# A change to a kernel

A Trainium2 kernel in raw Bass. Each change is traced through the code before it is run; then its result is given, and at the end why.

## The inputs

From the reference program:

~~~python
D_MODEL = 2048
BATCH = 1
SEQ = 256
DEPTH = 2
GRID_W = 64
CTX_LEN = 256
D_MIX = D_MODEL
SGU_WIDTH = D_MIX // 2
SGU_GROUPS = 8
SGU_GROUP_DIM = SGU_WIDTH // SGU_GROUPS
CHUNK = 128
ATTN_WIDTH = D_MIX - SGU_WIDTH
HEAD_DIM = 128
N_Q_HEADS = ATTN_WIDTH // HEAD_DIM
N_KV_HEADS = 2
KV_WIDTH = N_KV_HEADS * HEAD_DIM
Q_BLOCK = 128
ROPE_THETA = 10000.0
EPS = 1e-6
SPLIT_POINTS = (
    SGU_WIDTH,
    2 * SGU_WIDTH,
    3 * SGU_WIDTH,
    3 * SGU_WIDTH + ATTN_WIDTH,
    3 * SGU_WIDTH + ATTN_WIDTH + KV_WIDTH,
    3 * SGU_WIDTH + ATTN_WIDTH + 2 * KV_WIDTH,
)
KV_START = SPLIT_POINTS[3]
KV_END = SPLIT_POINTS[5]
D_IN = SPLIT_POINTS[5] + ATTN_WIDTH
CHUNK_2 = 64
N_EVEN = (DEPTH + 1) // 2
N_ODD = DEPTH // 2
ROPE_THETA_2 = 500000.0
NORM_EPS = 1e-5
A_HEADS = 8
A_HEAD_DIM = 128
A_ROPE_DIM = A_HEAD_DIM // 4
A_NOPE_DIM = A_HEAD_DIM - A_ROPE_DIM
A_V_DIM = 128
A_WIDTH = A_HEADS * A_V_DIM
A_Q_RANK = 512
A_KV_RANK = 256
IDX_HEADS = 16
IDX_DIM = 64
def setup_inputs(seed=0):
    out = dict(first_inputs(seed))
    for name, value in second_inputs(seed + 1).items():
        if name != "x":
            out[name + "_2"] = value
    return out
def setup_inputs(seed=0):
    import zlib
    import numpy as np
    out = dict(_drawn_inputs(seed))
    spreads = {}
    factors = {'ctx': 2.713,
     'norm_w': 3.719,
     'b_mod': 3.207,
     'b_sgu': 5.991,
     'v_norm_w': 7.041,
     'q_norm_w': 8.0,
     'k_norm_w': 8.0,
     'norm_xattn_2': 8.0,
     'norm_mem_2': 8.0,
     'final_norm_2': 23.643,
     'dsa_cq_norm_2': 3.555,
     'dsa_ckv_norm_2': 8.0,
     'dsa_kidx_norm_2': 3.547,
     'rwkv_w2_2': 3.675,
     'rwkv_a0_2': 3.6,
     'rwkv_k_k_2': 117.491,
     'rwkv_k_a_2': 17.704,
     'rwkv_ln_w_2': 25.082,
     'rwkv_ln_b_2': 28.987,
     's5_lam_re_2': 64.0,
     's5_lam_im_2': 22.176,
     's5_log_dt_2': 25.2,
     's5_b_re_2': 30.728,
     's5_b_im_2': 31.28,
     's5_c_re_2': 30.744,
     's5_c_im_2': 31.008,
     's5_b_glu_2': 200.0,
     'norm_ffn_2': 8.0,
     's5_w_glu_2': 38.224,
     'odd_w_in_2': 8.0,
     'odd_w_out_2': 8.0,
     's5_d_2': 8.0}
    for name, (base, spread) in spreads.items():
        noise = np.random.default_rng([zlib.crc32(name.encode()), seed]).standard_normal(out[name].shape)
        drawn = base * np.exp(spread * noise) if base else spread * noise
        out[name] = jnp.asarray(drawn.astype(out[name].dtype))
    for name, factor in factors.items():
        out[name] = (out[name] * factor).astype(out[name].dtype)
    return out
~~~

## The kernel

This version passes the check below. Parts that the changes do not touch are left out, as marked.

~~~python
from contextlib import ExitStack, contextmanager
from collections import defaultdict
import numpy as np
import concourse.bass as bass
from concourse import mybir
from concourse.alu_op_type import AluOpType as ALU
ACT = mybir.ActivationFunctionType
AX = mybir.AxisListType.X
F32 = mybir.dt.float32
F32R = mybir.dt.float32r
I32 = mybir.dt.int32
P = 128
# ... lines 13 to 16 left out
CH = 512
RING = 8
KS = 2
HD = 128
B1_COLS, B1_HALF = 5632, 1024
# ... lines 22 to 24 left out
RC = 32
# ... lines 26 to 39 left out
        self.e, self.sem, self.own = e, sem, own
# ... lines 41 to 43 left out
        return v if self.i is None or name not in self.slopes else self.i * self.slopes[name] + v
    def inc(self, ins, name=None):
        name = name or self.own
        ins.then_inc(self.sem(name), 1)
        self.cnt[name] += 1
        self.last = (name, self.cnt[name])
        return ins
    def sync(self):
        self.e.wait_ge(self.sem(self.last[0]), self.at(*self.last))
    def need(self, name, k=1):
        self.seen[name] += k
        self.e.wait_ge(self.sem(name), self.at(name, self.seen[name]))
    def flag(self, name):
        self.sync()
        self.e.nop().then_inc(self.sem(name), 1)
        self.cnt[name] += 1
    @contextmanager
    def loop(self, n, slopes):
        before = {k: self.cnt[k] + self.seen[k] for k in slopes}
# ... lines 63 to 78 left out
    def __init__(self, name, w, k, cols, tiles, owner, lead=0, split=True, unroll=False):
        self.name, self.w, self.tiles, self.owner, self.split = name, w, tiles, owner, split
# ... lines 81 to 106 left out
def two_blocks(nc, I, out, stop=None, dbg=None, dump=()):
    ctx = ExitStack()
    with ctx:
        sems = {}
        def sem(name):
            if name not in sems:
                sems[name] = ctx.enter_context(nc.semaphore(name))
            return sems[name]
# ... lines 115 to 132 left out
        rope = sb("rope", [P, 2, TT, HD])
# ... lines 134 to 140 left out
        qk_w = sb("qk_w", [P, 2, 2, HD])
# ... lines 142 to 149 left out
        stat = sb("stat", [P, 80])
        stat2 = sb("stat2", [P, 80])
        att_s = sb("att_s", [P, 16])
        stage = sb("stage", [P, 2, CH])
        prob = sb("prob", [P, 2, CH])
        prob_t = sb("prob_t", [P, 2, 4, P])
        cond = stage[:, 1, 0:2 * KT]
        angle = stage[:, 0, 0:256].rearrange("p (a b) -> p a b", b=64)
        trig = sb("trig", [P, 2, 48])
        mod_s = prob_t[:, :, :, :].rearrange("p a b c -> p a (b c)")
# ... lines 160 to 169 left out
        q_d = dram("q_d", (2 * SEQ, B1_HALF))
        def shaped(v, *shape):
            if len(shape) == 1:
                return v
            names = "abcd"[:len(shape)]
            return v.rearrange(f"p ({' '.join(names)}) -> p {' '.join(names)}", **dict(zip(names[1:], shape[1:])))
        def view(off, *shape):
            return shaped(big[:, off:off + int(np.prod(shape))], *shape)
        def pair(off, *shape):
            n = int(np.prod(shape))
            hi, lo = pairs[off, n]
            return Pair(shaped(hi[:, :], *shape), shaped(lo[:, :], *shape), view(off + n, *shape))
        x4_in = view(0, 4, D)
        x4_b1 = view(16384, 4, D)
        feat4 = pair(0, KT, 4 * P)
        xn4 = [[view(16384 + D * t, D) for t in range(4)],
               [view(24576 + D * t if t < 2 else 16384 + D * t, D) for t in range(4)]]
        mixes = [view(16384, 4, D), view(20480, 2, D)]
        vb = view(24576, 4, B1_HALF)
        qbs = [view(0, 4, B1_HALF), view(26624, 2, B1_HALF)]
        kvb = view(28672, 4, 512)
# ... lines 191 to 198 stand in the diff
        x4 = view(0, TT, D)
        feat = pair(4096, KT, SEQ)
        hid_t = pair(12288, FFN // 2 // P, SEQ)
        HID = [stage, prob]
        xn2 = view(16384, TT, D)
        memb = view(20480, TT, D)
        C1 = {"norm_w0": 0, "norm_w1": 16, "norm_mix0": 32, "norm_mix1": 48, "norm_xattn0": 64, "norm_xattn1": 80,
              "norm_mem0": 96, "norm_mem1": 112}
        C2 = {"norm_ffn0": 0, "norm_ffn1": 16, "s5_d": 32, "s5_b_glu": 48,
              "b_sgu0": 64, "b_sgu1": 72, "cq": 80}
        ROWS2 = 84
        CONSTS, ROWS = 15, 2 + len(C1) + len(C2)
        def col(name, n=KT):
            t, at = (cols1, C1[name]) if name in C1 else (cols2, C2[name])
            return t[:, at:at + n]
        def mod_col(layer, cond, part):
            at = ((layer * 2 + cond) * 2 + part) * KT
            return modc[:, at:at + KT]
        W = lambda name, i=None: I[name] if i is None else I[name][i]
# ... lines 218 to 226 left out
        for l in range(2):
# ... lines 228 to 239 left out
            g.append(Gemm(f"kv{l}", W("w_in", l), D, chunks(4096, 4608), 4, "act_free"))
            g.append(Gemm(f"zb{l}", W("w_in", l), D, chunks(4608, 5632), t, "act_free"))
            b1_items[l] += [("kv", g[-2], 0), ("zb", g[-1], 0, l)]
# ... lines 243 to 272 left out
        def b1_units(layer):
            units, mix = [], mixes[layer]
            for t in ([0, 1, 2, 3] if layer == 0 else [0, 1]):
                keys = [0, 1, 2, 3] if t < 2 else [2, 3]
                for h in range(8):
                    units.append(dict(
                        q=q_t[:, h, t * P:(t + 1) * P], k=k_t[:, h // 4, keys[0] * P:(keys[-1] + 1) * P],
                        v=[kvb[:, j, 256 + (h // 4) * HD:256 + (h // 4 + 1) * HD] for j in keys],
                        out=mix[:, t, B1_HALF + h * HD:B1_HALF + (h + 1) * HD], gated=True, bias=None))
# ... lines 282 to 288 left out
        def xat_units():
            return [dict(q=xa_qt[:, h, t * P:(t + 1) * P], k=xa_kt[:, h, :],
                         v=[xa_kv[:, j, 512 + h * HD:512 + (h + 1) * HD] for j in range(TT)],
                         out=xa_o[:, t, h * HD:(h + 1) * HD], gated=False, bias=None)
# ... lines 293 to 303 left out
        d_uk = view(6144, 2, 8, HD)
# ... lines 305 to 316 left out
        def dsa_units():
            return [dict(q=d_qt[:, h, t * P:(t + 1) * P], k=d_kt[:, h, :],
                         v=[d_v[:, j, h * HD:(h + 1) * HD] for j in range(TT)],
                         out=ya[:, t, h * HD:(h + 1) * HD], gated=False, bias=d_bias[:, t, :])
# ... lines 321 to 344 left out
        w_o = stage
# ... lines 346 to 366 left out
        def _(sp):
# ... lines 368 to 370 left out
            def load(g, w_cols, s, slot):
                kt = g.chunk_slots()[s]
                src = g.w[s * KS * P:(s * KS + kt) * P, :].rearrange("(q p) n -> p q n", p=P)
                n0, width = w_cols
                sp.dma_start(ring[:, slot, 1, 0:kt, 0:width], src[:, :, bass.ds(n0, width)]) \
# ... lines 376 to 420 left out
        def _(pool):
            L = Eng(pool, sem, "pool_step")
            def dma(dst, src, name):
                with nc.allow_non_contiguous_dma(reason="small constant"):
                    pool.dma_start(dst, src).then_inc(sem(name), 16)
            def row(src, n):
                return src.rearrange("(o n) -> o n", o=1).to_broadcast([P, n])
# ... lines 428 to 435 left out
            dma(invf[:, :], row(I["const_invf"], 24), "consts")
            dma(frame[:, :], row(I["start_frame_2"], 1), "consts")
            for l in range(2):
                dma(qk_w[:, l, 0], row(I["q_norm_w"][l], HD), "consts")
                dma(qk_w[:, l, 1], row(I["k_norm_w"][l], HD), "consts")
            dma(x4_in[:, 0:2], I["x"][0].rearrange("(t p) d -> p t d", p=P), "x_in")
            dma(x4_in[:, 2:4], I["ctx"][0].rearrange("(t p) d -> p t d", p=P), "x_in")
            for l in range(2):
                if f"b1_{l}" not in stages:
                    continue
                if l == 0:
                    for n, item in enumerate(b1_items[0]):
                        if item[0] == "mod" and MODS[item[1]][1] >= 8:
                            ml, mc = MODS[item[1]]
                            L.need("gate_chunk")
                            for j in range(4):
                                dma(g_d[ml, j][:, (mc - 8) * CH:(mc - 7) * CH], mod_s[32 * j:32 * j + 2, item[1] % 2], f"g_out{item[1] % 2}")
                        if item[0] == "in" and item[2] >= 6:
                            c = item[2] - 6
# ... lines 455 to 471 stand in the diff
                    L.need("mix_turned")
                    dma(x4_b1[:, 0:2], I["x"][0].rearrange("(t p) d -> p t d", p=P), "gate_in")
                    dma(x4_b1[:, 2:4], I["ctx"][0].rearrange("(t p) d -> p t d", p=P), "gate_in")
            if "even" in stages:
                L.need("x_norm_even")
                dma(x_d.rearrange("(t p) d -> p t d", p=P), x4_b1[:, 0:2], "x_out")
                pool.wait_ge(sem("x_out"), 16)
                L.need("even_h")
                dma(d_ckw, row(I["dsa_ckv_norm_2"][0], 256), "dsa_in")
                dma(d_kiw, row(I["dsa_kidx_norm_2"][0], 64), "dsa_in")
                L.need("uk_zero")
                for rt in range(2):
                    dma(d_uk[:, rt, :, 32:128], I["dsa_w_uk_2"][0][rt * P:(rt + 1) * P], "dsa_in")
                L.need("dsa_done")
                L.need("shift_zero")
                for t in range(TT):
                    dma(w_sh[1:P, t], hb[0:P - 1, t, A_COLS:], "shift_in")
                dma(w_sh[0:1, 1], hb[P - 1:P, 0, A_COLS:], "shift_in")
                for j, name in enumerate(("w0", "a0", "k_k", "k_a")):
                    dma(w_row[:, j], row(I[f"rwkv_{name}_2"][0], B_W), "rwkv_in")
                dma(w_row[:, 4], row(I["rwkv_r_k_2"][0].rearrange("h d -> (h d)"), B_W), "rwkv_in")
                dma(w_w2[0:64, 0], I["rwkv_w2_2"][0], "rwkv_in")
                dma(w_w2[0:64, 1], I["rwkv_a2_2"][0], "rwkv_in")
                for half, (c0, cw) in enumerate(((0, 2048), (2048, 1312))):
                    dma(w_mu[half], row(I["rwkv_mu_2"][0, c0:c0 + cw], cw), "mu_in")
                    if half == 0:
                        L.need("mu_used")
                for t in range(TT):
                    L.need("arbk_ready")
# ... lines 501 to 504 left out
                L.need("rows_done")
                dma(w_g2a[:, 0], I["rwkv_g2_2"][0, 0:P], "g2_in")
                dma(w_g2a[0:32, 1], I["rwkv_g2_2"][0, P:160], "g2_in")
                for c in range(NRC):
                    L.need("a_ready")
# ... lines 510 to 515 left out
                L.need("solved")
# ... lines 517 to 529 left out
                for c in range(NRC):
                    L.need("o_ready")
# ... lines 532 to 540 left out
                dma(w_ln[:, 0], row(I["rwkv_ln_w_2"][0], B_W), "o_in")
                dma(w_ln[:, 1], row(I["rwkv_ln_b_2"][0], B_W), "o_in")
                L.need("rwkv_done")
                dma(x4, x_d.rearrange("(t p) d -> p t d", p=P), "x_back")
            for l in range(2):
                if l == 1 and "odd" in stages:
                    L.need("lr_free")
                    for s, d in ((I["s5_lam_re_2"], s_lr[0:64, 0]), (I["s5_lam_im_2"], s_lr[0:64, 1])):
                        dma(d, s[0].rearrange("(r g) p -> r (g p)", g=2), "lam_in")
                    dma(s_ld, row(I["s5_log_dt_2"][0], P), "lam_in")
                    L.need("s5_free")
# ... lines 552 to 555 left out
                    L.need("x_norm_odd")
                    dma(x_d.rearrange("(t p) d -> p t d", p=P), x4, "x_out")
                    pool.wait_ge(sem("x_out"), 32)
                    L.need("s5_done")
                    dma(x4, x_d.rearrange("(t p) d -> p t d", p=P), "x_back")
                if f"xat{l}" in stages:
                    L.need("mem_free")
                    dma(memb, I["mem_2"][0].rearrange("(t p) d -> p t d", p=P), "mem_in")
            if "final" in stages:
                L.need("fin_free")
                dma(view(8192, D), row(I["final_norm_2"], D), "fin_in")
                for t in range(TT):
                    L.need("y_ready")
# ... lines 569 to 571 left out
        def _(pe):
# ... lines 573 to 660 left out
            def turn(blocks, freed="tp_free"):
# ... lines 662 to 667 left out
                for j, b in enumerate(blocks):
# ... lines 669 to 679 left out
            def attend(units):
                n = len(units)
                score_at, turned = {}, {}
                for i in range(n + 2):
# ... lines 684 to 688 left out
                    if 0 <= i - 1 < n:
# ... lines 690 to 695 left out
                        turned[i - 1] = turn([prob[:, (i - 1) % 2, j * P:(j + 1) * P] for j in range(len(u["v"]))], "prob_turned")
                    if i >= 2:
# ... lines 698 to 700 left out
                        for j, v in enumerate(u["v"]):
                            mm = pe.matmul(bank[:, 0:HD], prob_t[:, (i - 2) % 2, j, :], v,
# ... lines 703 to 708 left out
            def project(item):
                if item[0] == "rows":
# ... lines 711 to 713 left out
                kind, n = item[0:2]
# ... lines 715 to 720 left out
                        bank = begin("dve_free")
                        for k in range(4):
                            mm = pe.matmul(bank[:, 2 * k:2 * k + 2], mod_s[:, n % 2, k * P:(k + 1) * P], sel[:, :],
                                           start=True, stop=True)
                        E.inc(mm, "cols_full")
                else:
                    gemm(n, feat_lhs(feat4))
            if "load" in stages:
                pe.wait_ge(sem("cond_in"), 48)
                turn([rows_c[0:32, :]])
            if "mod" in stages:
                E.need("silu_ready")
                for item in mod_items:
                    project(item)
            def block1(l):
                g_out = gemms[f"b1_{l}"][-1]
                mix, qb = mixes[l], qbs[l]
                turn_all(lambda t: xn4[l][t], 4, D)
                E.need("feat_ready")
# ... lines 740 to 746 stand in the diff
                for t in range(tiles):
                    E.need("vn_ready")
                    for half in range(2):
                        bank = begin("dve_free")
                        for j in range(4):
                            g = half * 4 + j
                            mm = pe.matmul(bank[:, j * P:(j + 1) * P], sgu_t[:, g, :], vb[:, t, g * P:(g + 1) * P],
                                           start=True, stop=True)
                        E.inc(mm, "unit_full")
                for t in range(4):
                    E.need("qk_ready")
                    if t < tiles:
                        for h in (0, 4):
                            turn([qb[:, t, (h + j) * HD:(h + j + 1) * HD] for j in range(4)])
                    turn([kvb[:, t, j * HD:(j + 1) * HD] for j in range(2)])
                E.need("qkt_ready")
                attend(b1_units(l))
                turn_all(lambda t: mix[:, t, :], tiles, D)
                pe.wait_ge(sem("g8_in"), 16 * (l + 1))
# ... lines 766 to 771 left out
                gemm(g_out, feat_lhs(feat4))
            def even():
                g_in, g_uq, g_qi, g_uv, g_out = gemms["even"]
# ... lines 775 to 813 left out
                gemm(g_out, feat_lhs(feat_e))
            def rwkv():
# ... lines 816 to 860 left out
                ts = [slice(0, RC), slice(64, 64 + RC)]
# ... lines 862 to 870 left out
                for c in range(NRC):
# ... lines 872 to 877 left out
                    heads("dve_free", lambda hp, o: state(hp, o, 0) + [(w_G[c % 2][ts[o], hp, 0, :], kbv[ts[o], 1, hp, :])])
                    E.need("z_ready")
                    heads("dve_free", lambda hp, o: [(w_tt[ts[o], c * 8 + hp, :], w_z[ts[o], hp * 64:hp * 64 + 64])], at=RC)
# ... lines 881 to 931 left out
            def odd():
                g_in, g_glu, g_out = gemms["odd"]
# ... lines 934 to 949 left out
                for b in range(NB + 1):
                    if b < NB:
                        ts = slice(b * S5_STEP, (b + 1) * S5_STEP)
                        for k0 in range(0, KT, per_bank // 2):
                            banks = [begin("act_free") for _ in range(4)]
                            for j in range(4):
                                rows = slice(32 * j, 32 * j + 32)
                                for n in range(per_bank):
                                    k, ri = k0 + n // 2, n % 2
                                    mm = pe.matmul(banks[j][:, n * S5_STEP:(n + 1) * S5_STEP],
                                                   s_B[rows, k, ri, :], s_ut[rows, k, ts], start=True, stop=True)
# ... lines 961 to 981 left out
                gemm(g_out, feat_lhs(s_zs))
# ... lines 983 to 997 left out
        def _(act):
# ... lines 999 to 1046 left out
            def evac(g, fn, **kw):
                def empty(c, i):
                    n0, width = g.cols[c][0] - g.cols[0][0], g.cols[c][1]
                    if not isinstance(i, int):
                        n0 = i * (g.body * CH) + n0
                    for t in range(g.tiles):
                        fn(c, bass.ds(n0, width), t, take("gemm_full")[:, 0:width])
                    if g.name[:2] == "up" and c:
                        hi_parts(TT, CH, lambda t, k, n: hidden(c - 1, i, g.body, t))
                stream(g, empty, **kw)
            def hidden(c, i, body, t):
                at = 4 * c if isinstance(i, int) else i * (4 * body) + 4 * c
                return hid_t.at_reg(at, 4, slice(t * P, (t + 1) * P))
            def hi_parts(tiles, width, dst):
                if isinstance(dst, Pair):
                    d = dst
                    dst = lambda t, k, n: d.at(k, n, slice(t * P, (t + 1) * P))
                for t in range(tiles):
                    for k in range(0, width // P, 4):
                        d_ = dst(t, k, min(4, width // P - k))
                        E.need("raw_ready")
                        E.inc(f(d_.hi, d_.raw, ACT.Copy), "hi_ready")
            def copy_to(dst):
                return lambda c, cs, t, bank: E.inc(f(dst[:, t, cs], bank, ACT.Copy), "act_free")
            def square_sums(src, junk, tiles, eps_col):
                for t in range(tiles):
# ... lines 1073 to 1081 stand in the diff
                for i in range(n + 2):
                    if i < n:
                        u, s = units[i], i % 2
                        E.need("nmax_ready")
                        nk = u["k"].shape[-1]
                        if u["bias"] is None:
                            bank = take("score_full")
                            E.inc(f(prob[:, s, 0:nk], bank[:, 0:nk], ACT.Exp, bias=att_s[:, s:s + 1], scale=HD ** -0.5,
                                    accum_out=att_s[:, 2 + s:3 + s]), "act_free")
                        else:
                            skip("score_full", 1)
                            E.inc(f(prob[:, s, 0:nk], prob[:, s, 0:nk], ACT.Exp, bias=att_s[:, s:s + 1],
                                    accum_out=att_s[:, 2 + s:3 + s]), "p_ready")
                    if 0 <= i - 1 < n:
                        w = len(units[i - 1]["v"]) * P
                        bank, count = prob_turns[turn_n]
                        turn_n += 1
                        act.wait_ge(sem("tp_full"), count)
                        if i >= 3:
                            E.need("pv_full")
                        E.inc(f(prob_t[:, (i - 1) % 2].rearrange("p k t -> p (k t)")[:, 0:w], tp[bank][:, 0:w], ACT.Copy), "prob_turned")
# ... lines 1103 to 1126 left out
            def project(item, to_mix=None):
                if item[0] == "rows":
                    return
                kind, n = item[0:2]
                if kind == "mod":
                    def keep(c, cs, t, bank):
                        if n >= 2:
# ... lines 1134 to 1136 left out
                            else:
                                E.need(f"g_out{n % 2}", 64)
# ... lines 1139 to 1149 left out
                elif kind == "in":
                    evac(n, lambda c, cs, t, bank: to_mix(item[2] + c, cs, t, bank), unroll=True)
                elif kind == "kv":
                    E.need("za_used", 2)
                    evac(n, lambda c, cs, t, bank: E.inc(f(kvb[:, t], bank, ACT.Copy), "act_free"))
                else:
                    evac(n, lambda c, cs, t, bank: E.inc(
                        f(mixes[item[3]][:, t, B1_HALF + c * CH:B1_HALF + (c + 1) * CH], bank, ACT.Silu), "act_free"))
            if "mod" in stages:
                for item in mod_items:
                    project(item)
            def block1(l):
                g_out = gemms[f"b1_{l}"][-1]
                mix, qb, tiles = mixes[l], qbs[l], g_out.tiles
# ... lines 1164 to 1171 left out
                n_q = [0]
                def to_mix(c, cs, t, bank):
                    n0 = c * CH
                    if c < 2:
                        E.inc(f(mix[:, t, n0:n0 + CH], bank, ACT.Gelu_apprx_tanh), "act_free")
                    elif c < 4:
                        E.inc(f(vb[:, t, n0 - 1024:n0 - 1024 + CH], bank, ACT.Gelu_apprx_tanh), "act_free")
                    elif c < 6:
                        if za[0] >= 2:
                            E.need("za_used")
                        E.inc(f(stage[:, za[0] % 2], bank, ACT.Silu), "act_free")
                        E.flag("za_ready")
                        za[0] += 1
                    elif l == 0:
                        if n_q[0] >= 2:
                            E.need(f"q_out{n_q[0] % 2}", 16)
                        E.inc(f(prob[:, n_q[0] % 2], bank, ACT.Copy), "act_free")
                        E.flag("q_chunk")
                        n_q[0] += 1
                    else:
# ... lines 1192 to 1199 stand in the diff
                skip("unit_full", 8)
                stream(g_out)
            def even():
                g_in, g_uq, g_qi, g_uv, g_out = gemms["even"]
                E.need("x_ready")
                square_sums(lambda t: x4_b1[:, t], lambda t: xn_e[:, t], TT, 1)
                hi_parts(TT, D, feat_e)
                def to_hb(c, cs, t, bank):
                    if c == 7 and t == 1:
                        E.need("x_out", 16)
                    E.inc(f(hb[:, t, cs], bank, ACT.Copy), "act_free")
                evac(g_in, to_hb)
                E.flag("even_h")
                root(6)
                evac(g_uq, lambda c, cs, t, bank: E.inc(f(d_q[:, t, c * CH:(c + 1) * CH], bank, ACT.Copy), "act_free"))
                evac(g_qi, lambda c, cs, t, bank: E.inc(f(d_qi[:, t, c * CH:(c + 1) * CH], bank, ACT.Copy), "act_free"))
                evac(g_uv, lambda c, cs, t, bank: E.inc(f(d_v[:, t, c * CH:(c + 1) * CH], bank, ACT.Copy), "act_free"))
                E.flag("dsa_proj")
                for h in range(8):
                    E.inc(f(d_kt[:, h, :], take("unit_full")[:, 0:SEQ], ACT.Copy), "act_free")
# ... lines 1220 to 1223 left out
                slots = [stage[:, 0], stage[:, 1], prob[:, 0], prob[:, 1]]
# ... lines 1225 to 1232 left out
                for t in range(TT):
# ... lines 1234 to 1242 left out
                    root(B_H)
# ... lines 1244 to 1261 left out
                for c in range(NRC):
# ... lines 1263 to 1266 left out
                    for o in range(2):
                        ts = slice(64 * o, 64 * o + RC)
                        E.inc(f(w_o[ts, c % 2], banks[o][ts, :], ACT.Copy), "act_free")
                    E.flag("o_ready")
                root(2 * B_H)
                hi_parts(TT, D, feat_e)
                stream(g_out)
# ... lines 1274 to 1301 left out
            def odd():
                g_in, g_glu, g_out = gemms["odd"]
# ... lines 1304 to 1316 left out
                for b in range(NB + 1):
# ... lines 1318 to 1326 left out
                    if b:
                        ts = slice((b - 1) * S5_STEP, b * S5_STEP)
                        for h, k0 in enumerate(range(0, KT, per_bank)):
                            skip("unit_full", 1)
                            E.need("y_ready_s5")
                            E.inc(f(s_ut[:, k0:k0 + per_bank, ts], stage[:, h].rearrange("p (k t) -> p k t", t=S5_STEP),
# ... lines 1333 to 1344 left out
                stream(g_out)
# ... lines 1346 to 1363 left out
        def _(dve):
            E = Eng(dve, sem, "dve_step")
# ... lines 1366 to 1380 left out
            def tt(out, a, b, op, name=None):
                return E.inc(dve.tensor_tensor(out, a, b, op), name)
            def ts(out, a, s1, s2, op0, op1=None, name=None):
                ins = dve.tensor_scalar(out, a, s1, s2, op0, op1) if op1 is not None else dve.tensor_scalar(out, a, s1, s2, op0)
                return E.inc(ins, name)
            def stt(out, a, s, b, op0, op1, name=None):
                return E.inc(dve.scalar_tensor_tensor(out=out, in0=a, scalar=s, in1=b, op0=op0, op1=op1), name)
            def along(v, n):
                return v.unsqueeze(2).to_broadcast([v.shape[0], v.shape[1], n])
            def over(v, k):
                return v.unsqueeze(1).to_broadcast([v.shape[0], k, v.shape[1]])
            def blocks(v, d):
                return v.rearrange("p (h d) -> p h d", d=d)
            def norm(src, dst, tiles, name="src_ready"):
                E.need("sd_ready")
                E.inc(dve.reciprocal(stat2[:, 0:tiles], stat2[:, 0:tiles]))
                E.sync()
                for t in range(tiles):
                    ts(dst(t), src(t), stat2[:, t:t + 1], None, ALU.mult, name=name)
# ... lines 1400 to 1434 left out
            def turn_split(dst, tiles, width, scale=None, shift=None):
                todo = []
                for t in range(tiles):
                    for k in range(0, width // P, 4):
# ... lines 1439 to 1443 left out
                        else:
                            tt(d.raw, bank, along(scale(t)[:, k:k + n], P), ALU.mult, "dve_step" if shift else "raw_ready")
                        if shift is not None:
                            E.sync()
                            tt(d.raw, d.raw, along(shift(t)[:, k:k + n], P), ALU.add, "raw_ready")
# ... lines 1449 to 1453 left out
            def turn_evac(dst, tiles, width, scale=None, shift=None):
                for t in range(tiles):
                    for k in range(0, width // P, 4):
# ... lines 1457 to 1461 left out
                        else:
                            tt(d, bank, along(scale(t)[:, k:k + n], P), ALU.mult, "tp_free")
                        if shift is not None:
                            E.sync()
                            tt(d, d, along(shift(t)[:, k:k + n], P), ALU.add)
# ... lines 1467 to 1476 left out
            def means(out, src, heads, d, sq):
                tt(sq, src, src, ALU.mult)
                E.sync()
                E.inc(dve.tensor_reduce(out, blocks(sq, d), AX, ALU.add))
            def attend(units):
                nonlocal g_n, t_n
                n = len(units)
                for i in range(n + 2):
                    if i < n:
                        u, s = units[i], i % 2
                        nk = u["k"].shape[-1]
                        if u["bias"] is None:
# ... lines 1489 to 1493 left out
                            ts(att_s[:, s:s + 1], att_s[:, 4 + s:5 + s], -HD ** -0.5, None, ALU.mult, name="nmax_ready")
                        else:
                            bank = take("score_full")
                            stt(prob[:, s, 0:nk], bank[:, 0:nk], HD ** -0.5, u["bias"], ALU.mult, ALU.add, "dve_free")
                            E.sync()
                            E.inc(dve.tensor_reduce(att_s[:, 4 + s:5 + s], prob[:, s, 0:nk], AX, ALU.max))
                            E.sync()
                            ts(att_s[:, s:s + 1], att_s[:, 4 + s:5 + s], -1.0, None, ALU.mult, name="nmax_ready")
                    if 0 <= i - 1 < n:
                        E.need("tp_full")
                        t_n += 1
                        E.inc(dve.reciprocal(att_s[:, 8 + (i - 1) % 4:9 + (i - 1) % 4], att_s[:, 2 + (i - 1) % 2:3 + (i - 1) % 2]))
                    if i >= 2:
# ... lines 1507 to 1509 left out
                        if u["gated"]:
                            stt(u["out"], bank[:, 0:HD], att_s[:, r:r + 1], u["out"], ALU.mult, ALU.mult, "dve_free")
                        else:
                            ts(u["out"], bank[:, 0:HD], att_s[:, r:r + 1], None, ALU.mult, name="dve_free")
                E.sync()
            def wrap(ang, r, rc):
# ... lines 1516 to 1518 left out
                ts(rc, ang, 1.0 / TWO_PI, magic, ALU.mult, ALU.add)
                E.sync()
                ts(rc, rc, -magic, None, ALU.add)
# ... lines 1522 to 1527 left out
                ts(rc, r, TWO_PI / 4, TWO_PI / 2, ALU.add, ALU.is_gt)
                E.sync()
                ts(rc, rc, -TWO_PI, TWO_PI / 4, ALU.mult, ALU.add)
# ... lines 1531 to 1533 left out
                for v in (r, rc):
                    ts(v, v, top, -top, ALU.min, ALU.max)
            if "load" in stages:
# ... lines 1537 to 1545 left out
                E.inc(dve.tensor_copy(stat[:, 0:TT], posi[:, :]))
                E.sync()
                for t in range(TT):
                    ts(angle[:, 2, 24 * t:24 * t + 24], invf[:, :], stat[:, t:t + 1], None, ALU.mult)
# ... lines 1550 to 1553 left out
            def project(item, hook=None):
                nonlocal t_n
                if item[0] == "rows":
# ... lines 1557 to 1562 left out
                kind, n = item[0:2]
# ... lines 1564 to 1576 left out
                            tt(at, bank[:, :, z], cols3[:, 32 * l + 4 * c:32 * l + 4 * c + 4], ALU.add, "dve_free" if z else None)
                        if part:
                            E.sync()
                            for z in range(2):
                                at = mod_col(l, z, part)[:, k0:k0 + 4]
                                stt(at, at, 1.0, col(f"norm_w{l}")[:, k0:k0 + 4], ALU.add, ALU.mult)
                        E.sync()
                else:
                    stream(n, hook, unroll=True)
            if "mod" in stages:
                for item in mod_items:
                    project(item)
            def block1(l):
                g_out = gemms[f"b1_{l}"][-1]
                tiles = g_out.tiles
                mix, qb = mixes[l], qbs[l]
                norm(lambda t: (x4_b1 if l else x4_in)[:, t], lambda t: xn4[l][t], 4)
                turn_split(feat4, 4, D, lambda t: mod_col(l, t // 2, 1), lambda t: mod_col(l, t // 2, 0))
                def gate_u(c, i):
                    for t in range(tiles if c in (4, 5) else 0):
# ... lines 1597 to 1626 stand in the diff
                for t in range(tiles):
                    for half in range(2):
                        bank = take("unit_full")
                        for j in range(4):
                            g = half * 4 + j
# ... lines 1632 to 1637 stand in the diff
                    if t < tiles:
                        parts.append((blocks(qb[:, t], HD), 8, stat2[:, 32 + t * 8:40 + t * 8], 0))
                    for v, n, r, w in parts:
                        tt(v, v, along(r, HD), ALU.mult)
                        E.sync()
                        tt(v, v, over(qk_w[:, l, w], n), ALU.mult)
                        E.sync()
                        if t < TT:
                            rot = sq[:, 0:n * HD]
                            for a in range(2):
                                half = lambda z, x: z.rearrange("p h (r a d) -> p h r a d", r=2, a=2)[:, :, :, x, :]
                                sin = rope[:, 1, t].rearrange("p (r a d) -> p r a d", r=2, a=2)[:, :, a, :]
                                for hh in range(2):
                                    pick = lambda z, x: z.rearrange("p h (r a d) -> p h r a d", r=2, a=2)[:, :, hh, x, :]
                                    tt(pick(blocks(rot, HD), a), pick(v, 1 - a), over(sin[:, hh], n), ALU.mult)
                            E.sync()
                            tt(v, v, over(rope[:, 0, t], n), ALU.mult)
                            E.sync()
                            tt(v, v, blocks(rot, HD), ALU.add)
                            E.sync()
# ... lines 1658 to 1679 left out
                def add_gated(c, i):
                    for t in range(tiles):
                        bank = take("gemm_full")
                        cs = slice(c * CH, (c + 1) * CH)
                        tt(stage[:, t % 2], bank[:, :], gate[:, t // 2, cs], ALU.mult, "dve_free")
                        E.sync()
                        tt(x4_b1[:, t, cs], x4_b1[:, t, cs], stage[:, t % 2], ALU.add)
                stream(g_out, add_gated, unroll=True)
# ... lines 1688 to 1698 left out
            def even():
                g_in, g_uq, g_qi, g_uv, g_out = gemms["even"]
# ... lines 1701 to 1709 left out
                for t in range(TT):
                    for j, (c0, cw) in enumerate(((0, 512), (512, 256), (800, 64))):
# ... lines 1712 to 1714 left out
                        s = stat[:, 3 * t + j:3 * t + j + 1]
                        E.inc(dve.tensor_reduce(s, d_tmp[:, 0:cw], AX, ALU.add))
                        E.sync()
                        ts(s, s, 1.0 / cw, 1e-5, ALU.mult, ALU.add)
                E.flag("ms_ready")
                E.need("sd_ready")
                E.inc(dve.reciprocal(stat2[:, 0:6], stat2[:, 0:6]))
# ... lines 1722 to 1724 left out
                for t in range(TT):
                    for j, (c0, cw) in enumerate(((0, 512), (512, 256), (800, 64))):
                        v = hb[:, t, c0:c0 + cw]
                        dst = v if j < 2 else d_kid[:, t, 0:64]
                        ts(dst, v, stat2[:, 3 * t + j:3 * t + j + 1], None, ALU.mult)
# ... lines 1730 to 1732 left out
                    ts(hb[:, t, 864:880], hb[:, t, 864:880], 0.25 * 0.125, None, ALU.mult)
# ... lines 1734 to 1740 left out
                for t in range(TT):
                    cs = slice(t * P, (t + 1) * P)
                    sq = lambda b, n: b[:, 0:n * P].rearrange("p (k t) -> p k t", t=P)
                    tt(d_cqt[:, :, cs], sq(turned(), 4), along(col("cq", 4), P), ALU.mult, "tp_free")
                    E.inc(dve.tensor_copy(d_ckt[:, :, cs], sq(turned(), 2)), "tp_free")
# ... lines 1746 to 1754 left out
                for t in range(TT):
                    q = blocks(d_q[:, t], HD)
                    rotate(q[:, :, 0:16], q[:, :, 16:32], trig[:, t, 0:16], trig[:, t, 24:40], d_tmp, 8, 16)
                    q = blocks(d_qi[:, t], 64)
# ... lines 1759 to 1765 left out
                slots = [stage[:, 0], stage[:, 1], prob[:, 0], prob[:, 1]]
                for t in range(TT):
                    score = d_score[:, t]
                    for hp in range(8):
                        E.need("rl_ready")
                        r = slots[(t * 8 + hp) % 4]
                        for o in range(2):
# ... lines 1773 to 1775 left out
                            if h == 0:
                                ts(score, r[:, 0:SEQ], w, None, ALU.mult)
# ... lines 1778 to 1792 left out
                    ts(d_bias[:, t], work, TAKEN, None, ALU.is_equal)
                    E.sync()
                    ts(d_bias[:, t], d_bias[:, t], -1.0, 1e30, ALU.add, ALU.mult)
# ... lines 1796 to 1802 left out
                residual(g_out)
            def rwkv():
# ... lines 1805 to 1820 left out
                for t in range(TT):
# ... lines 1822 to 1836 left out
                    means(stat[:, 0:B_H], T1, B_H, B_D, T2)
                    E.sync()
                    ts(stat[:, 0:B_H], stat[:, 0:B_H], 1e-24, None, ALU.max, name="ms_ready")
                    E.need("sd_ready")
                    E.inc(dve.reciprocal(stat2[:, 0:B_H], stat2[:, 0:B_H]))
                    E.sync()
                    tt(blocks(T1, B_D), blocks(T1, B_D), along(stat2[:, 0:B_H], B_D), ALU.mult)
# ... lines 1844 to 1851 left out
                    E.inc(dve.tensor_reduce(w_bon[:, t], blocks(T2, B_D), AX, ALU.add))
# ... lines 1853 to 1879 left out
                for c in range(NRC):
                    if c >= 2:
                        E.need(f"a_out{c % 2}", 32)
                    for o in range(2):
                        rs = slice(64 * o, 64 * o + RC)
                        bank = take("unit_full")
                        tt(blocks(w_a[rs, c % 2], RC), blocks(bank[rs, 0:8 * RC], RC), strict(o, 8), ALU.mult, "dve_free")
# ... lines 1887 to 1901 left out
                def within(c):
# ... lines 1903 to 1907 left out
                    for o in range(2):
                        bank = take("unit_full")[us[o], 0:8 * RC]
                        tt(G[us[o], :, 1, :], blocks(bank, RC), over(mask32[us[o], RC:], 8), ALU.mult, "dve_free")
                    E.flag("G_ready")
                within(0)
                for c in range(NRC):
# ... lines 1914 to 1916 left out
                    for o in range(2):
                        ts(w_kbv[c % 2][us[o], 1].rearrange("p h d -> p (h d)"), take("unit_full")[us[o], :], -1.0, None,
                           ALU.mult, name="dve_free")
                    E.flag("u_ready")
                    if c < NRC - 1:
# ... lines 1922 to 1931 left out
                        tt(new, new, along(w_pc[:, :, c], B_D), ALU.mult)
# ... lines 1933 to 1936 left out
                for t in range(TT):
                    o = hb[:, t, R0:R0 + B_W]
                    m = stat[:, t * B_H:(t + 1) * B_H]
                    E.inc(dve.tensor_reduce(m, blocks(o, B_D), AX, ALU.add))
                    E.sync()
                    ts(m, m, 1.0 / B_D, None, ALU.mult)
                    E.sync()
                    tt(blocks(o, B_D), blocks(o, B_D), along(m, B_D), ALU.subtract)
                    E.sync()
                    means(m, o, B_H, B_D, w_t[:, 0])
                    E.sync()
                    ts(m, m, 1.0 / B_D, 64e-5, ALU.mult, ALU.add)
                    E.sync()
                E.flag("ms_ready")
                E.need("sd_ready")
                E.inc(dve.reciprocal(stat2[:, 0:2 * B_H], stat2[:, 0:2 * B_H]))
                E.sync()
                for t in range(TT):
                    o, g, v = (hb[:, t, x:x + B_W] for x in (R0, K0, V0))
                    tt(blocks(w_t[:, 0], B_D), blocks(v, B_D), along(w_bon[:, t], B_D), ALU.mult)
                    tt(blocks(o, B_D), blocks(o, B_D), along(stat2[:, t * B_H:(t + 1) * B_H], B_D), ALU.mult)
# ... lines 1958 to 2009 left out
            def odd():
                g_in, g_glu, g_out = gemms["odd"]
# ... lines 2012 to 2024 left out
                ts(lam(0), lam(0), -1e-4, None, ALU.min)
# ... lines 2026 to 2039 left out
                ts(lam(9), lam(7), -1.0, None, ALU.add)
                E.sync()
                E.inc(dve.reciprocal(lam(10), lam(10)))
# ... lines 2043 to 2055 left out
                ts(s_l2[:, 1, 1], lam(8), -1.0, None, ALU.mult)
                E.sync()
                E.need("s5_in", 64)
                t1, t2 = (x[:, :, :].rearrange("p a b -> p (a b)").rearrange("p (r i) -> p r i", i=16) for x in (stage, prob))
                for ri in range(2):
                    E.inc(dve.memset(s_be[ri], 0.0))
                    tt(t1, (s_br, s_bi)[ri], along(lam(2), 16), ALU.mult)
                    tt(t2, (s_bi, s_br)[ri], along(lam(5), 16), ALU.mult)
# ... lines 2064 to 2068 left out
                for ri in range(2):
                    for g in range(2):
                        ts(s_ce[ri][:, :, g, :], s_cn[ri], gmask[:, g:g + 1], -1.0 if ri else 1.0, ALU.mult, ALU.mult)
# ... lines 2072 to 2091 left out
                        dve.wait_ge(sem("dve_step"), E.at("dve_step", E.cnt["dve_step"] - 1))
                        tt(re_im[:, :, :, k], both, s_l2[:, :, :, k], ALU.mult)
                    for k in halves:
                        dve.wait_ge(sem("dve_step"), E.at("dve_step", E.cnt["dve_step"] - 1))
                        tt(h[:, :, k], h[:, :, k], re_im[:, 0, :, k], ALU.add)
                    for k in halves:
                        dve.wait_ge(sem("dve_step"), E.at("dve_step", E.cnt["dve_step"] - 1))
# ... lines 2099 to 2104 left out
                for b in range(NB + 1):
# ... lines 2106 to 2112 left out
                    if b:
                        ts_ = slice((b - 1) * S5_STEP, b * S5_STEP)
                        for h, k0 in enumerate(range(0, KT, per_bank)):
                            y = stage[:, h].rearrange("p (k t) -> p k t", t=S5_STEP)
# ... lines 2117 to 2119 left out
                            tt(y, s_ut[:, ks, ts_], along(col("s5_d")[:, ks], S5_STEP), ALU.mult)
# ... lines 2121 to 2135 left out
                for t in range(TT):
                    for k in range(0, KT, 4):
                        bank = turned()[:, :].rearrange("p (k t) -> p k t", t=P)
                        tt(s_pre[:, k:k + 4, t * P:(t + 1) * P], bank, along(col("s5_b_glu")[:, k:k + 4], P), ALU.add, "tp_free")
# ... lines 2140 to 2148 left out
                residual(g_out)
# ... lines 2150 to 2170 left out
_INS = ["x", "c", "ctx", "c_ctx", "norm_w", "w_mod", "b_mod", "w_in", "w_sgu", "b_sgu", "v_norm_w", "q_norm_w",
# ... lines 2172 to 2212 left out
~~~

## The check

Each version is built for the chip and then run in the instruction-level simulator with its race detector on. The run must end, and the outputs must be finite and agree with the reference within bounds. A version can fail by a data race, a semaphore race, a deadlock, NaN or inf, wrong values, a read of memory that it has not written, or a refusal by the build. The simulator fills memory that was never written with NaN and refuses most reads of bytes that still belong to an earlier tile. The race detector takes semaphore waits and drains, with what follows from them, as order. Queue order serves between TensorE's matmuls and transposes, except in the row-tile case below; on another engine it does not order a compute instruction's write after an earlier compute instruction's read, whatever the distance. It also counts as data races, when nothing orders them, two engines on one PSUM bank and 32-partition quadrant, reads included; two matmuls from different row tiles of one tiling mode into one bank and quadrant; and two Pool instructions in which different Q7 cores both read or both write the same 16 partitions, the cores being counted from each operand's start partition. A wait on an engine's compute instruction covers its earlier compute instructions. Most reads of SBUF or PSUM bytes last written under another tensor's name are refused, padding included.

## Change 1, to the kernel above

~~~diff
--- before.py
+++ after.py
@@ -191,8 +191,8 @@
         q_t = view(8192, 8, 4 * P)
         k_t = view(12288, 2, 4 * P)
         sgu_t = view(13312, 8, P)
-        sgu_raw = view(14336, 8, P)
-        vnw_row = view(15360, B1_HALF)
+        sgu_raw = stage[:, :, :].rearrange("p a b -> p (a b)").rearrange("p (g q) -> p g q", q=P)
+        vnw_row = prob_t[:, :, :, :].rearrange("p a b c -> p (a b c)")
         gate = view(24576, 2, D)
         gate_b = view(28672, D)
         rows1, rows2, rows3, rows_c = (view(24576 + i * P, P) for i in range(4))
@@ -455,17 +455,18 @@
                             for t in range(4):
                                 L.need("q_chunk")
                                 dma(q_d[t * P:(t + 1) * P, c * CH:(c + 1) * CH], prob[:, t % 2], f"q_out{t % 2}")
-                L.need("proj_done")
+                L.need("stage_free")
+                dma(sgu_raw, I["w_sgu"][l].rearrange("g p q -> p g q"), "sgu_in")
                 if l == 0:
+                    for j in range(2):
+                        pool.wait_ge(sem(f"g_out{j}"), 16 * 4 * 4)
+                dma(vnw_row, row(I["v_norm_w"][l].rearrange("g d -> (g d)"), B1_HALF), "vnw_in")
+                if l == 0:
+                    L.need("proj_done")
                     for j in range(2):
                         pool.wait_ge(sem(f"q_out{j}"), 16 * 4)
                     dma(qbs[0], q_d.rearrange("(t p) d -> p t d", p=P), "q_in")
-                dma(vnw_row, row(I["v_norm_w"][l].rearrange("g d -> (g d)"), B1_HALF), "sgu_in")
-                dma(sgu_raw, I["w_sgu"][l].rearrange("g p q -> p g q"), "sgu_in")
                 L.need("att_done")
-                if l == 0:
-                    for j in range(2):
-                        pool.wait_ge(sem(f"g_out{j}"), 16 * 4 * 4)
                 dma(gate[0:8, 0], g_d[l].rearrange("j c d -> (j c) d"), "g8_in")
                 dma(gate_b, row(I["b_mod"][l, 2 * D:3 * D], D), "gate_in")
                 if l == 0:
@@ -740,7 +741,7 @@
                 for item in b1_items[l]:
                     project(item)
                 tiles = g_out.tiles
-                pe.wait_ge(sem("sgu_in"), 32 * (l + 1))
+                pe.wait_ge(sem("sgu_in"), 16 * (l + 1))
                 for g in (0, 4):
                     turn([sgu_raw[:, g + j, :] for j in range(4)])
                 E.need("sgu_t_ready")
@@ -1073,9 +1074,9 @@
                     E.inc(f(junk(t), src(t), ACT.Square, accum_out=stat[:, t:t + 1]))
                 E.sync()
                 E.inc(f(stat2[:, 0:tiles], stat[:, 0:tiles], ACT.Sqrt, bias=eps[:, eps_col:eps_col + 1], scale=1.0 / D), "sd_ready")
-            def root(n):
+            def root(n, n0=0):
                 E.need("ms_ready")
-                E.inc(f(stat2[:, 0:n], stat[:, 0:n], ACT.Sqrt), "sd_ready")
+                E.inc(f(stat2[:, n0:n], stat[:, n0:n], ACT.Sqrt), "sd_ready")
             def attend(units):
                 nonlocal g_n, turn_n
                 n = len(units)
@@ -1192,8 +1193,10 @@
                         E.inc(f(qb[:, t, n0 - 3072:n0 - 3072 + CH], bank, ACT.Copy), "act_free")
                 for item in b1_items[l]:
                     project(item, to_mix)
+                    if item[0] == "kv":
+                        root(8 * tiles)
                 E.flag("proj_done")
-                root(72)
+                root(72, 32)
                 skip("unit_full", 2 * g_out.tiles)
                 attend(b1_units(l))
                 hi_parts(tiles, D, feat4)
@@ -1597,30 +1600,42 @@
                         E.need("za_ready")
                         m = mix[:, t, (c - 4) * CH:(c - 3) * CH]
                         tt(m, m, stage[:, ((c - 4) * tiles + t) % 2], ALU.mult, "za_used")
+                    if c == 5:
+                        E.sync()
+                        for t in range(tiles):
+                            means(stat[:, t * 8:t * 8 + 8], vb[:, t], 8, HD, stage[:, :, :].rearrange("p a b -> p (a b)"))
+                            E.sync()
+                        ts(stat[:, 0:8 * tiles], stat[:, 0:8 * tiles], 1.0 / HD, 1e-6, ALU.mult, ALU.add, "ms_ready")
+                        E.flag("stage_free")
+                def norm_v():
+                    E.need("sd_ready")
+                    E.inc(dve.reciprocal(stat2[:, 0:8 * tiles], stat2[:, 0:8 * tiles]))
+                    E.sync()
+                    for t in range(tiles):
+                        v = blocks(vb[:, t], HD)
+                        tt(v, v, along(stat2[:, t * 8:t * 8 + 8], HD), ALU.mult)
+                    E.need("vnw_in", 16)
+                    E.sync()
+                    for t in range(tiles):
+                        tt(vb[:, t], vb[:, t], vnw_row, ALU.mult, "vn_ready")
+                def means_q():
+                    for t in range(tiles):
+                        means(stat[:, 32 + t * 8:40 + t * 8], qb[:, t], 8, HD, sq)
+                        E.sync()
+                sq = prob[:, :, :].rearrange("p a b -> p (a b)")
                 for item in b1_items[l]:
                     project(item, (lambda c, i: gate_u(item[2] + c, i)) if item[0] == "in" else None)
+                    if item[0] == "kv":
+                        norm_v()
+                        if l == 0:
+                            for j in range(2):
+                                dve.wait_ge(sem(f"q_out{j}"), 16 * 4)
+                        for t in range(4):
+                            means(stat[:, 64 + t * 2:66 + t * 2], kvb[:, t, 0:256], 2, HD, sq[:, 0:256])
+                            E.sync()
+                        if l:
+                            means_q()
                 E.need("proj_done")
-                if l == 0:
-                    E.need("q_in", 16)
-                sq = prob[:, :, :].rearrange("p a b -> p (a b)")
-                for t in range(4):
-                    if t < tiles:
-                        means(stat[:, t * 8:t * 8 + 8], vb[:, t], 8, HD, sq)
-                        E.sync()
-                        means(stat[:, 32 + t * 8:40 + t * 8], qb[:, t], 8, HD, sq)
-                        E.sync()
-                    means(stat[:, 64 + t * 2:66 + t * 2], kvb[:, t, 0:256], 2, HD, sq[:, 0:256])
-                    E.sync()
-                ts(stat[:, 0:72], stat[:, 0:72], 1.0 / HD, 1e-6, ALU.mult, ALU.add, "ms_ready")
-                E.need("sd_ready")
-                E.inc(dve.reciprocal(stat2[:, 0:72], stat2[:, 0:72]))
-                E.need("sgu_in", 32)
-                E.sync()
-                for t in range(tiles):
-                    v = blocks(vb[:, t], HD)
-                    tt(v, v, along(stat2[:, t * 8:t * 8 + 8], HD), ALU.mult)
-                    E.sync()
-                    tt(vb[:, t], vb[:, t], vnw_row, ALU.mult, "vn_ready")
                 for h in range(2):
                     E.inc(dve.tensor_copy(sgu_t[:, h * 4:h * 4 + 4], turned()[:, :].rearrange("p (k t) -> p k t", t=P)), "tp_free")
                 E.flag("sgu_t_ready")
@@ -1632,6 +1647,13 @@
                             m = mix[:, t, g * P:(g + 1) * P]
                             stt(m, bank[:, j * P:(j + 1) * P], col(f"b_sgu{l}", 8)[:, g:g + 1], m, ALU.add, ALU.mult,
                                 "dve_free" if j == 3 else None)
+                if l == 0:
+                    E.need("q_in", 16)
+                    means_q()
+                ts(stat[:, 32:72], stat[:, 32:72], 1.0 / HD, 1e-6, ALU.mult, ALU.add, "ms_ready")
+                E.need("sd_ready")
+                E.inc(dve.reciprocal(stat2[:, 32:72], stat2[:, 32:72]))
+                E.sync()
                 for t in range(4):
                     k = blocks(kvb[:, t, 0:256], HD)
                     parts = [(k, 2, stat2[:, 64 + t * 2:66 + t * 2], 1)]
~~~

### Trace

1. Hunks in order.
 - Views: `sgu_raw` moves to `stage` (2 x 512 = 8 x 128 = 1024 floats); `vnw_row` moves to `prob_t` (2 x 4 x 128 = 1024).
 - Pool: new wait `stage_free`, then the `sgu_in` DMA, the `g_out` waits (moved up), the `vnw_in` DMA, and only then `proj_done`, `q_out` and `q_in`.
 - PE: `sgu_in` threshold 32(l+1) becomes 16(l+1).
 - ACT: `root(n, n0=0)`; `root(8 * tiles)` after item "kv"; `root(72, 32)` after `proj_done`.
 - DVE: v means in the c == 5 hook, with `stage` as scratch; `norm_v` and kv means after "kv"; q means after "kv" for l = 1, after the unit loop for l = 0; then scale and reciprocal of columns 32:72.

2. Does the v mean at c == 5 read finished data? ACT writes `vb` at c = 2, 3, then `stage` at c = 4, 5, with `E.flag("za_ready")` after each tile. `flag` syncs on the latest ACT instruction, which covers the earlier `vb` copies. DVE has needed every `za_ready` of c = 5 before the means begin. Closed for both layers (8 flags for l = 0, 4 for l = 1).

3. Can the scratch write to `stage` overtake a gate read? The last read is the `tt(m, m, stage[...], ..., "za_used")`. The hook calls `E.sync()`, which waits on that last increment. Inside `means` the square is synced before the reduce, and another `E.sync()` follows before the next t. ACT's last write of `stage` was seen through `za_ready`. Closed.

4. Is the DMA into `stage` ordered? The `ts(..., "ms_ready")` follows the last reduce; `E.flag("stage_free")` waits on it and increments from a nop. Pool waits 1 for l = 0 and 2 for l = 1. No printed ACT item after c = 5 in the block's projection writes `stage`: q goes to `prob` or `qb`, kv to `kvb`, zb to `mixes`. For l = 1 the DVE flag also comes after `add_gated` of layer 0. Closed.

5. Is the PE count right? There is one 16-increment `sgu_in` DMA per layer: totals 16 and 32, matching 16(l+1). The layer 1 DMA follows the layer 1 flag, long after PE's layer 0 wait, since DVE took the turned banks in between. No two share a flight. After PE's turns, DVE's `turned()` copies wait for PE, so the later `add_gated` write of `stage` is after both the DMA and the PE read. Closed.

6. Who else holds `prob_t` when `vnw_row` arrives at l = 0? `mod_s` is the same memory. Gate chunks 8..11 of two layers make 8 items, 4 per parity, each with 4 DMAs of 16: 4 x 4 x 16 = 256, exactly `16 * 4 * 4`. Pool waits for that on both semaphores, so the DMA reads have ended. The non-gate chunks are read by PE through `mod_s[:, n % 2, ...]`. ACT's `keep` branches at n >= 2 to a reuse wait; the gate side is `E.need(f"g_out{n % 2}", 64)`, while the other side is left out. If gate chunks come last in number order, items 20 and 21 rewrite the slots of 18 and 19 after their consumers. The order of `MODS` is left out; no printed line contradicts it.

7. Can the wait for `vnw_in` deadlock? DVE reaches it after "kv". Pool issues that DMA after its loop over `b1_items[0]` (all `gate_chunk` and `q_chunk`), `stage_free` and `g_out`. The q chunks are items before "kv". Were a gate item after "kv", DVE would stall while Pool waited for an ACT result, a cycle if that result needed work that DVE must still do. The printed line `b1_items[l] += [("kv", g[-2], 0), ("zb", g[-1], 0, l)]` appends kv and zb at the end of what was built; lines 243 to 272 could still insert items but are left out. On the printed lines the cycle is absent. Pool does not need `proj_done` before this DMA, so that possible cycle is gone too.

8. Does the ACT and DVE exchange at "kv" close? ACT finishes the kv evacuation, then `root` needs `ms_ready`, which DVE gave at c == 5. ACT writes `stat2[:, 0:32]` (0:16 at l = 1); DVE's old read of `stat2` in `norm` precedes that `ms_ready`. DVE needs `sd_ready`, then reciprocal, sync, multiply. The ACT Sqrt comes after the kv and q copies on ACT, so `sd_ready` also covers `kvb` and, for l = 1, `qb`. The kv means are therefore safe before `proj_done`. Closed.

9. `norm_v`: all first multiplies, `E.need("vnw_in", 16)`, `E.sync()`, then all second multiplies with "vn_ready". The sync waits on the last first multiply, covering all. PE needs one `vn_ready` per tile: 4, then 2. The threshold is 16 then 32. Closed.

10. Is `prob` free for the kv scratch? At l = 0, ACT writes it for q and Pool's DMAs read it: 2 chunks x 4 tiles, 4 per parity, 64 on each `q_out`. DVE waits `16 * 4` on both. At l = 1 q goes straight to `qb`, and layer 0's attention ended before DVE's later work. Closed.

11. Does the l = 0 `q_in` still avoid live features? `qbs[0]` is columns 0:4096, which overlaps feat4's place. Its DMA still follows `proj_done`, which follows ACT's last gemm bank, hence PE's reads. DVE waits `q_in` before `means_q`. The sgu turns and unit matmuls need only `sgu_in`, `vn_ready`, `sgu_t_ready`, DVE frees and ACT frees that ACT gives before `proj_done`, so ACT waiting in `root(72, 32)` does not stop them. Then `ms_ready` comes and ACT proceeds. No cycle.

12. Columns 32:72 of `stat`: l = 0 writes q 32:64 and kv 64:72. At l = 1 q writes 32:48 and kv 64:72; 48:64 hold finite layer 0 values that no tile of layer 1 uses. `means_q` syncs after each reduce, so the `ts` is ordered. `root(72, 32)` writes 32:72 only; `stat2[:, 0:32]` was consumed in `norm_v`. The factor 1/HD and 1e-6 is applied once to each range. Values match.

13. Who next writes `prob_t`? ACT in `attend`, after `root(72, 32)` needed the second `ms_ready`. That `ts` is later on DVE than the `vnw_row` reads, and DVE had waited for the DMA. For l = 1, the DMA write follows `stage_free`, which follows DVE's consumption of all layer 0 PV banks, hence PE's reads of `prob_t`. Closed.

14. Does `gate[0:8, 0]` still follow the writes to `g_d`? Pool's `g_out` waits now come earlier on the same sequencer and no later `g_out` DMA exists. The Trainium skill's DMA page asks for a completion wait before issuing the dependent DMA, which this is. Closed.

15. Other callers of `root` pass one argument and keep n0 = 0. `sq` is bound before `means_q` is called. Both new views keep their own tensor's name for writer and reader. DVE operands are SBUF fp32 across all partitions.

16. Weighing: every printed access closes. The riskiest new access is the DMA of `vnw_row` over `mod_s`, closed by `pool.wait_ge(sem(f"g_out{j}"), 16 * 4 * 4)` and, for the column chunks, by the slot reuse order in unseen lines. The remaining doubt is the position of the modulation items, which could give a deadlock or a race. The forecast is a pass.

Verdict before the run: it passes the check (chance of passing: 76 in 100).

### Result

The version passed the check.

## Why change 1 passed

A near version failed with a data race:

~~~text
RaceCondition: Single-core race (core 0)
READ(stat2) without proper synchronization with prior op WRITE(stat2) which is DVE instruction #762, but this READ is only synchronized with DVE instructions through #761.
Prior Instruction I-24321 : DVE Reciprocal wait:S[sd_ready]>=6 out=[dt.float32@stat2_set+32:[[80, 128], [1, 40]]] in=[dt.float32@stat2_set+32:[[80, 128], [1, 40]]]  update:S[dve_step]++1
Current Instruction I-24342 : DVE TensorTensor out=[dt.float32@big_set+28672:[[30720, 128], [1, 256]]] in=[dt.float32@big_set+28672:[[30720, 128], [1, 256]], dt.float32@stat2_set+64:[[80, 128], [1, 2], [0, 128]]] op=AluOpType.mult  update:S[dve_step]++1
~~~

From that version to this one:

~~~diff
--- before.py
+++ after.py
@@ -1637,13 +1637,7 @@
                             means_q()
                 E.need("proj_done")
-                if l == 0:
-                    E.need("q_in", 16)
-                    means_q()
-                ts(stat[:, 32:72], stat[:, 32:72], 1.0 / HD, 1e-6, ALU.mult, ALU.add, "ms_ready")
                 for h in range(2):
                     E.inc(dve.tensor_copy(sgu_t[:, h * 4:h * 4 + 4], turned()[:, :].rearrange("p (k t) -> p k t", t=P)), "tp_free")
                 E.flag("sgu_t_ready")
-                E.need("sd_ready")
-                E.inc(dve.reciprocal(stat2[:, 32:72], stat2[:, 32:72]))
                 for t in range(tiles):
                     for half in range(2):
@@ -1654,4 +1648,11 @@
                             stt(m, bank[:, j * P:(j + 1) * P], col(f"b_sgu{l}", 8)[:, g:g + 1], m, ALU.add, ALU.mult,
                                 "dve_free" if j == 3 else None)
+                if l == 0:
+                    E.need("q_in", 16)
+                    means_q()
+                ts(stat[:, 32:72], stat[:, 32:72], 1.0 / HD, 1e-6, ALU.mult, ALU.add, "ms_ready")
+                E.need("sd_ready")
+                E.inc(dve.reciprocal(stat2[:, 32:72], stat2[:, 32:72]))
+                E.sync()
                 for t in range(4):
                     k = blocks(kvb[:, t, 0:256], HD)
~~~

The easiest place to break was the second reciprocal, `dve.reciprocal(stat2[:, 32:72], stat2[:, 32:72])`. The rotary loop then reads those columns through `along(r, HD)`. The `E.sync()` directly after the reciprocal makes DVE wait for its `dve_step` increment.

The near version issued that reciprocal before the unit loop and had no `E.sync()` after it. Its message names exactly this pair: Reciprocal #762 writes 40 columns from `stat2` 32, and I-24342 reads `stat2` from 64 to scale 256 columns at `big` 28672, which is `kvb` for t = 0. The read was ordered only through #761. The deciding rule is the message's: queue position on DVE does not order this read after the write.

`sd_ready>=6` points to layer 1, likely because each layer has three square-root signals. Layer 1 has 2 x 2 = 4 unit banks against 8 in layer 0. Layer 0's extra `unit_full` waits likely cover the reciprocal through bank reuse, but the bank count is left out.

The Trainium skill also calls a same-engine read-after-write unsafe without a wait, yet reports that one intervening DVE op removed the stale read. Many stand between here, so damage on a chip is doubtful (not run).

The trace in hindsight. The forecast was right, but no step decided the near version's pair. Step 8 checked "reciprocal, sync, multiply" only for `norm_v`. Step 12 closed the `ts` and `root(72, 32)` without following the second reciprocal to its readers.

Step 16 claims more than the trace showed in "every printed access closes": that write and read were never followed, though the `E.sync()` after the reciprocal does close them.

Step 2 is loose in its count: after "every `za_ready` of c = 5" it gives "8 flags for l = 0, 4 for l = 1": c = 5 alone has 4 and 2; 8 and 4 count c = 4 and 5 together.

Steps 6 and 7 rested on the left-out `MODS` order and item list. The pass settles both doubts for the simulator: no race on `prob_t` and no deadlock at `vnw_in`.

To carry over. When a change moves or splits a DVE statistic chain, follow each reciprocal to its first reader and find the wait that covers that instruction itself; other DVE work or PE handshakes in between may cover only earlier ones, and may differ between layers with different tile counts.
